# A change to a kernel

A Trainium2 kernel in raw Bass. Each change is traced through the code before it is run; then its result is given, and at the end why.

## The inputs

From the reference program:

~~~python
D_MODEL = 1024
BATCH = 1
SEQ = 256
DEPTH = 1
CHUNK = 64
MIX_WIDTH = D_MODEL
ATT_WIDTH = D_MODEL // 2
HD = 64
N_Q = ATT_WIDTH // HD
N_KV = 2
GROUP = N_Q // N_KV
ML_WIDTH = MIX_WIDTH - ATT_WIDTH
ML_H = 4
ML_D = ML_WIDTH // ML_H
CONV_W = 4
ROPE_THETA = 10000.0
ATT_Q_W = N_Q * HD
ATT_KV_W = N_KV * HD
IN_SIZES = (ATT_Q_W, ATT_KV_W, ATT_KV_W, ML_WIDTH, ML_WIDTH, ML_WIDTH, ML_WIDTH, ML_H, ML_H)
IN_WIDTH = ATT_Q_W + 2 * ATT_KV_W + 4 * ML_WIDTH + 2 * ML_H
N_MEM = 256
MEM_HEADS = 4
MEM_HD = D_MODEL // MEM_HEADS
N_EXPERTS = 32
TOP_K = 4
D_FF = D_MODEL
SWIGLU_LIMIT = 7.0
SWIGLU_ALPHA = 1.702
MOE_BLOCK = 256
DEEPNORM_ALPHA = (2.0 * DEPTH) ** 0.25
DEEPNORM_BETA = (8.0 * DEPTH) ** -0.25
LN_EPS = 1e-5
kernel_name = 'hybrid_swa_mlstm_moe_encoder_layer'
_drawn_inputs = setup_inputs
def setup_inputs(seed: int = 0) -> dict:
    key = jax.random.key(seed)
    ks = iter(jax.random.split(key, 32))
    nrm = lambda shape: jax.random.normal(next(ks), shape, jnp.float32)
    L = DEPTH
    beta = DEEPNORM_BETA
    col_scale = np.concatenate([
        np.ones(ATT_Q_W + ATT_KV_W), np.full(ATT_KV_W, beta),
        np.ones(2 * ML_WIDTH), np.full(ML_WIDTH, beta), np.ones(ML_WIDTH + 2 * ML_H)]).astype(np.float32)
    return {
        'x': nrm((BATCH, SEQ, D_MODEL)),
        'mem': nrm((BATCH, N_MEM, D_MODEL)),
        'w_in': nrm((L, D_MODEL, IN_WIDTH)) * (D_MODEL ** -0.5) * jnp.asarray(col_scale),
        'conv_w': nrm((L, CONV_W, 2 * ML_WIDTH)) * (CONV_W ** -0.5),
        'conv_b': 0.02 * nrm((L, 2 * ML_WIDTH)),
        'attn_sinks': 0.5 * nrm((L, N_Q)),
        'b_igate': 0.1 * nrm((L, ML_H)),
        'b_fgate': jnp.linspace(3.0, 6.0, ML_H)[None, :] + 0.1 * nrm((L, ML_H)),
        'mlstm_norm_w': 1.0 + 0.02 * nrm((L, ML_WIDTH)),
        'w_out': nrm((L, MIX_WIDTH, D_MODEL)) * (MIX_WIDTH ** -0.5) * beta,
        'ln1_g': 1.0 + 0.02 * nrm((L, D_MODEL)),
        'ln1_b': 0.02 * nrm((L, D_MODEL)),
        'w_cq': nrm((L, D_MODEL, D_MODEL)) * (D_MODEL ** -0.5),
        'w_ck': nrm((L, D_MODEL, D_MODEL)) * (D_MODEL ** -0.5),
        'w_cv': nrm((L, D_MODEL, D_MODEL)) * (D_MODEL ** -0.5) * beta,
        'w_co': nrm((L, D_MODEL, D_MODEL)) * (D_MODEL ** -0.5) * beta,
        'ln2_g': 1.0 + 0.02 * nrm((L, D_MODEL)),
        'ln2_b': 0.02 * nrm((L, D_MODEL)),
        'w_router': nrm((L, D_MODEL, N_EXPERTS)) * (D_MODEL ** -0.5),
        'b_router': 0.01 * nrm((L, N_EXPERTS)),
        'w_gu': nrm((L, N_EXPERTS, D_MODEL, 2 * D_FF)) * (D_MODEL ** -0.5) * beta,
        'b_gu': 0.02 * nrm((L, N_EXPERTS, 2 * D_FF)),
        'w_down': nrm((L, N_EXPERTS, D_FF, D_MODEL)) * (D_FF ** -0.5) * beta,
        'b_down': 0.02 * nrm((L, N_EXPERTS, D_MODEL)),
        'ln3_g': 1.0 + 0.02 * nrm((L, D_MODEL)),
        'ln3_b': 0.02 * nrm((L, D_MODEL)),
    }
def setup_inputs(seed=0):
    import zlib
    import numpy as np
    out = dict(_drawn_inputs(seed))
    spreads = {}
    factors = {'conv_b': 8.0,
     'attn_sinks': 56.068,
     'b_igate': 64.0,
     'mlstm_norm_w': 23.522,
     'b_router': 7.414,
     'b_gu': 8.0,
     'b_down': 6.277,
     'ln3_g': 8.03,
     'ln3_b': 7.986}
    for name, (base, spread) in spreads.items():
        noise = np.random.default_rng([zlib.crc32(name.encode()), seed]).standard_normal(out[name].shape)
        drawn = base * np.exp(spread * noise) if base else spread * noise
        out[name] = __import__('jax').numpy.asarray(drawn.astype(out[name].dtype))
    for name, factor in factors.items():
        out[name] = (out[name] * factor).astype(out[name].dtype)
    return out
~~~

## The kernel

This version passes the check below. Parts that the changes do not touch are left out, as marked.

~~~python
from contextlib import ExitStack
import concourse.bass as bass
from concourse import mybir
F32 = mybir.dt.float32
BF16 = mybir.dt.bfloat16
I32 = mybir.dt.int32
U32 = mybir.dt.uint32
ALU = mybir.AluOpType
ACT = mybir.ActivationFunctionType
AX_X = mybir.AxisListType.X
P = 128
D = 1024
SEQ = 256
TT = SEQ // P
KT = D // P
CHUNK = 64
NCHUNK = SEQ // CHUNK
HD = 64
N_Q = 8
N_KV = 2
GROUP = N_Q // N_KV
ML_W = 512
ML_H = 4
# ... lines 24 to 34 left out
BIG = 1.0e30
C_AQ, C_AK, C_MQ, C_MK, C_MV, C_MO, C_GATE = 0, 512, 768, 1280, 1792, 2304, 2816
VG = 136
KV_W = P + VG
HEAD = 4
# ... lines 40 to 42 left out
Q = D // GROUPS
MAX_PASSES = N_EXP + (SEQ * TOP_K) // (SLOTS + 1) + 2
EXP_CHUNKS = 6
UNROLL = 2
LOOPS = N_EXP // UNROLL
SLOT = 4096
# ... lines 49 to 54 stand in the diff
UNITS_PER_EXPERT = EXP_CHUNKS // 2
UNIT_SLOT = [6, 4, 0, 8, 10, 2]
FILL_ORDER = [(0, 2), (0, 0), (0, 1), (0, 4), (0, 5), (0, 3), (1, 1), (1, 2), (1, 0), (1, 4), (1, 5), (1, 3)]
E_TRI, E_COS, E_SIN, E_NEG, E_POS, E_PAR = 0, 128, 384, 640, 768, 896
# ... lines 59 to 63 left out
def front_slot(piece):
    n = PIECES.index(piece)
    return n % FRONT_SLOTS, n // FRONT_SLOTS + (n % FRONT_SLOTS > 0)
def layer_program(nc, x, xT, memT, w_kv, w_mq, w_in, conv_p, early, early_par, late, w_out, ln_p, ln2_cols, w_cq, w_ck, w_cv, w_co,
                  w_router, b_router, w_gu, b_gu, w_down, b_down, out):
    with ExitStack() as ctx:
        def sb(name, shape, dt=F32):
            return ctx.enter_context(nc.sbuf_tensor(name, shape, dt))
        def sem(name):
            return ctx.enter_context(nc.semaphore(name))
        ring = sb("ring", [P, RING * SLOT])
        res = sb("res", [P, TT, D])
# ... lines 76 to 81 left out
        wk = sb("wk", [P, 3424])
        psum = [ctx.enter_context(nc.psum_tensor(f"bank{i}", [P, 512], F32)) for i in range(8)]
        def slot_words(i):
            return ring[:, i * SLOT:(i + 1) * SLOT]
        half = SLOT // 2
        S6, S7, S8, S9, S10, S11 = (slot_words(i) for i in range(6, 12))
# ... lines 88 to 90 left out
        memT_sb = S9[:, half:SLOT].rearrange("p (k t) -> p k t", k=KT)
        qbuf = S10[:, 0:half]
        early_c = S10[:, half:half + E_W]
        xk = S11[:, 0:half].rearrange("p (k t) -> p k t", k=KT)
        tT = xk
        lnp = S11[:, half:SLOT]
        ln3p = S6[:, 0:2 * D]
        normal_rows, rstd_last = S6[:, 2 * D:3 * D], S6[:, 3 * D:3 * D + P]
        aqT = qbuf[:, 0:1024].rearrange("p (m t) -> p m t", m=4)
# ... lines 100 to 107 left out
        prob = S6[:, 0:2048].rearrange("p (t h k) -> p t h k", t=TT, h=N_Q)
# ... lines 109 to 114 left out
        qrot = S6[:, 3072:4096].rearrange("p (m t) -> p m t", m=4)
        masked = S6[:, 3072:4096].rearrange("p (t h s) -> p t h s", t=TT, h=ML_H)
        mkT = S7[:, 0:1024].rearrange("p (m t) -> p m t", m=4)
        mv1 = S7[:, 1024:2056].rearrange("p (t h d) -> p t h d", t=TT, h=ML_H)
        sigo = S7[:, 2056:3080].rearrange("p (t n) -> p t n", t=TT)
        akT = S7[:, 3080:3080 + CHUNK + SEQ]
        akrot = S7[:, 3400:3400 + SEQ]
        tri = early_c[:, E_TRI:E_TRI + P]
        cosT, sinT = early_c[:, E_COS:E_COS + SEQ], early_c[:, E_SIN:E_SIN + SEQ]
        negm, posm = early_c[:, E_NEG:E_NEG + P], early_c[:, E_POS:E_POS + P]
        sinks, bgate, normw = (early_c[:, E_PAR:E_PAR + 8], early_c[:, E_PAR + 8:E_PAR + 16],
# ... lines 126 to 156 left out
        co_quarter = [[slot_words(front_slot(nm)[0])[:, half * h:half * h + half].rearrange("p (k n) -> p k n", k=KT // 2) for nm in ("co1", "co0")]
# ... lines 158 to 160 left out
        co_s4_rest = wk[:, 2976:3360].rearrange("p (k t) -> p k t", k=KT // 2 - 1)
        co_t1 = lnp.rearrange("p (k n) -> p k n", k=KT // 2)
# ... lines 163 to 168 stand in the diff
        xg = wk[:, 0:256].rearrange("p (b g s) -> p b g s", b=2, g=GROUPS)
        xg_second = sm[:, 0:256].rearrange("p (b g s) -> p b g s", b=2, g=GROUPS)
# ... lines 171 to 176 left out
        ucl = wk[:, 1408:1408 + Q]
        act = ucl
# ... lines 179 to 185 stand in the diff
        others = wk[:, 448:512].rearrange("p (t e) -> p t e", t=TT)
        shift = wk[:, 384:448].rearrange("p (t e) -> p t e", t=TT)
# ... lines 188 to 232 left out
        amax = sm[:, 172:188].rearrange("p (t h) -> p t h", t=TT)
        asum = sm[:, 188:204].rearrange("p (t h) -> p t h", t=TT)
        asnk = sm[:, 204:220].rearrange("p (t h) -> p t h", t=TT)
# ... lines 236 to 242 left out
        epsc = sm[:, 298:299]
# ... lines 244 to 246 left out
        slot_landed = {i: sem(f"slot_landed{i}") for i in (*range(FRONT_SLOTS), *range(FRONT_SLOTS, RING, 2))}
# ... lines 248 to 253 stand in the diff
        conv_landed, bgu_landed = sem("conv_landed"), sem("bgu_landed")
# ... lines 255 to 262 left out
        decay_ready, sraw_ready, wts_ready, num_ready = sem("decay_ready"), sem("sraw_ready"), sem("wts_ready"), sem("num_ready")
        sig_ready, qk_ready = sem("sig_ready"), sem("qk_ready")
        fm_ready, dmin_ready, hvar_ready, hln_ready, hm_ready = sem("fm_ready"), sem("dmin_ready"), sem("hvar_ready"), sem("hln_ready"), sem("hm_ready")
        rope_ready, krot_ready, qrot_ready = sem("rope_ready"), sem("krot_ready"), sem("qrot_ready")
        sco_ready, sco_read, pmax_ready, pexp_ready, prob_ready = sem("sco_ready"), sem("sco_read"), sem("pmax_ready"), sem("pexp_ready"), sem("prob_ready")
# ... lines 268 to 281 left out
        bdown_split, bdown_moved = sem("bdown_split"), sem("bdown_moved")
# ... lines 283 to 288 left out
        num_read, tail_step = sem("num_read"), sem("tail_step")
        dve_step, act_step, pool_step = sem("dve_step"), sem("act_step"), sem("pool_step")
# ... lines 291 to 295 left out
        def slot_view(s, n):
            return slot_words(s)[:, 0:KT * n].rearrange("p (k n) -> p k n", k=KT)
        SOURCE = {"mk": (w_in, C_MK, 512), "mo": (w_in, C_MO, 512), "mv": (w_in, C_MV, 512),
                  "aq": (w_in, C_AQ, 512)}
        for nm, w in (("ck", w_ck), ("wo", w_out), ("cv", w_cv), ("cq", w_cq), ("co", w_co)):
            for i in range(2):
                SOURCE[f"{nm}{i}"] = (w, 512 * i, 512)
# ... lines 303 to 309 stand in the diff
        pair_taken = [sem("pair_taken0"), sem("pair_taken1")]
        taken = {u: pair_taken[i % 2] for i, u in enumerate(UNITS)}
        TAKEN_BEFORE = {u: sum(TAKES[w] for w in UNITS[i % 2:i:2]) for i, u in enumerate(UNITS)}
        def unit_banks(u):
            p_ = PAIR_COUNT[u][0]
            return psum[2 * p_], psum[2 * p_ + 1]
        def wait_unit(eng, u):
            eng.wait_ge(pair_ready[PAIR_COUNT[u][0]], PAIR_COUNT[u][1])
        def wait_piece_used(eng, piece):
            if piece == "cv0":
# ... lines 320 to 325 stand in the diff
                eng.wait_ge(wo_product, 7)
            elif piece in ("cq0", "cq1"):
                eng.wait_ge(cq_product, 7)
            else:
                wait_unit(eng, piece)
        def wait_taken(eng, u):
            eng.wait_ge(taken[u], TAKEN_BEFORE[u] + TAKES[u])
        block = ctx.enter_context(nc.Block())
        @block.sync
        def _(sp):
            kv_w = slot_view(0, KV_W)
            for i in range(HEAD):
                kk = slice(HEAD_K * i, HEAD_K * i + HEAD_K)
                sp.dma_start(xk[:, kk, :], xT[:, kk, :]).then_inc(head_landed[i], 16)
                sp.dma_start(kv_w[:, kk, :], w_kv[:, kk, :]).then_inc(head_landed[i], 16)
            def load_piece(n, piece):
                if n >= FRONT_SLOTS:
                    wait_piece_used(sp, PIECES[n - FRONT_SLOTS])
# ... lines 344 to 360 stand in the diff
                landed = unit_landed[e * UNITS_PER_EXPERT + c // 2] if c % 2 else slot_landed[chunk_slot(e, c)]
                sp.dma_start(slot_words(chunk_slot(e, c)), src[:, (c % 2) * SLOT:(c % 2) * SLOT + SLOT]).then_inc(landed, 16)
# ... lines 363 to 366 left out
            for n in range(UNROLL * EXP_CHUNKS):
# ... lines 368 to 371 left out
                if n < RING:
                    if s < FRONT_SLOTS:
                        wait_piece_used(sp, PIECES[max(i for i in range(len(PIECES)) if i % FRONT_SLOTS == s)])
# ... lines 375 to 413 left out
            def load_in_pieces(e, u, i, used):
                at = UNIT_SLOT[u * UNITS_PER_EXPERT + i]
                src = w_gu[bass.ds(e, 1), i].rearrange("o p n -> (o p) n") if i < 2 else w_down[bass.ds(e, 1)].rearrange("o p n -> (o p) n")
                for h in range(2):
                    sp.wait_ge(chunk_used[2 * i + h], used)
                    sp.nop(nofuse=True)
                    landed = unit_landed[u * UNITS_PER_EXPERT + i] if h else slot_landed[at]
# ... lines 421 to 442 left out
            sp.dma_start(out[P:2 * P, 512:D], res[:, 1, 512:D]).then_inc(stored, 16)
            sp.wait_ge(final_ready, 2)
            sp.dma_start(out[0:P, 512:D], normal_rows[:, 512:D]).then_inc(stored, 16)
            sp.wait_ge(stored, 32 * TT)
        @block.gpsimd
        def _(pool):
            steps_done = [0]
            def link(ins):
                steps_done[0] += 1
                ins.then_inc(pool_step, 1)
                pool.wait_ge(pool_step, steps_done[0])
# ... lines 454 to 465 left out
            link(nc.gpsimd.tensor_copy(bgu3[low, :], bgu_rest[low, :]))
# ... lines 467 to 472 stand in the diff
            link(nc.gpsimd.tensor_copy(bdown_parts[low, :], bdown_rest[low, :]))
            link(nc.gpsimd.tensor_tensor(bdown_raw[low, :], bdown_rest[low, :], bdown_parts[low, :], ALU.subtract))
            link(nc.gpsimd.tensor_copy(bdown_parts[low, :], bdown_raw[low, :]))
            nc.gpsimd.memset(lnm, 0.0).then_inc(bdown_split, 1)
# ... lines 477 to 482 left out
            pool.wait_ge(memT_landed, 16)
            for i in range(2):
                s, n = front_slot(f"cv{i}")
                pool.wait_ge(slot_landed[s], 16 * n)
# ... lines 487 to 494 left out
            wait_taken(pool, "cvA")
# ... lines 496 to 511 left out
        def _(pe):
            mm = nc.tensor.matmul
            def open_unit(u):
                i = UNITS.index(u)
                if i > 1:
                    wait_taken(pe, UNITS[i - 2])
                return unit_banks(u)
            def close_unit(u, ins):
                ins.then_inc(pair_ready[PAIR_COUNT[u][0]], 1)
            def landed(piece):
                s, n = front_slot(piece)
                pe.wait_ge(slot_landed[s], 16 * n)
                return slot_view(s, SOURCE[piece][2])
            def project_T(u, rhs, between=None):
                banks = open_unit(u)
                halves = None
                if u == "mq":
                    pe.wait_ge(mq_half, 16)
                    halves = slot_words(front_slot(u)[0]).rearrange("p (h k n) -> p h k n", h=2, k=KT)
                else:
                    w = landed(u)
                for m in range(4):
                    if between and m == 3:
                        between()
                    if u == "mq" and m == 2:
                        pe.wait_ge(slot_landed[front_slot(u)[0]], 16)
                    for k in range(KT):
                        cols = halves[:, m // 2, k, (m % 2) * P:(m % 2) * P + P] if u == "mq" else w[:, k, m * P:(m + 1) * P]
                        ins = mm(banks[m // 2][:, (m % 2) * 256:(m % 2) * 256 + 256], cols, rhs[:, k, :],
                                 start=k == 0, stop=k == KT - 1)
# ... lines 542 to 556 stand in the diff
            b0, b1 = open_unit("akav")
            w = slot_view(0, KV_W)
            for k in range(KT):
                if k % HEAD_K == 0:
                    pe.wait_ge(head_landed[k // HEAD_K], 32)
                mm(b0[:, 0:SEQ], w[:, k, 0:P], xk[:, k, :], start=k == 0, stop=k == KT - 1)
                for t in range(TT):
                    ins = mm(b1[:, VG * t:VG * t + VG], xk[:, k, t * P:(t + 1) * P], w[:, k, P:KV_W], start=k == 0 and t == 0, stop=k == KT - 1,
                             skip_group_check=True)
# ... lines 566 to 573 left out
            def turn_parts(n):
                pe.wait_ge(parts_ready, n)
                mm(psum[7][0:ROWS, 0:P], value_parts, ident_b, start=True, stop=True).then_inc(turned, 1)
            def spread_rows(n):
                pe.wait_ge(rows_ready, 2 * n)
                for t in range(TT):
                    ins = mm(psum[5 + t][:].rearrange("p (h s) -> p h s", h=ML_H), ones_b[0:ROWS, :], row_parts[:, t], start=True, stop=True)
                ins.then_inc(crow_ready, 1)
# ... lines 582 to 599 stand in the diff
                    if t == 0:
                        ins = mm(o, decay[:, 0, h, :], mv1[:, 0, h, :], start=True, stop=True)
                    else:
# ... lines 603 to 628 stand in the diff
                    ins = nc.tensor.transpose(psum[4 + 2 * t + h // 4][:, (h % 4) * P:(h % 4) * P + P], prob[:, t, h, :], ident)
                ins.then_inc(pT_ready, 1)
            pe.wait_ge(hm_ready, 2)
            b = open_unit("hmT")
            for t in range(TT):
                for h in range(ML_H):
# ... lines 635 to 646 left out
            wait_taken(pe, "hmT")
            landed("wo0")
            landed("wo1")
            X, Y, Z = psum[4], psum[5], psum[6]
            quarter_product(X, mixed[0][0], wo_quarter[0][0]).then_inc(wo_product, 1)
            wait_taken(pe, "pv")
# ... lines 653 to 694 left out
            X, Y, Z = psum[0], psum[1], psum[2]
# ... lines 696 to 745 left out
            X, Y, Z = psum[4], psum[5], psum[6]
# ... lines 747 to 824 left out
            def scatter(end=False):
                for t in range(TT):
                    for d in range(2):
                        r = slice(64 * d, 64 * d + 64)
                        ins = mm(psum[2 * t + d][:], scatT[r, t * P:(t + 1) * P], ysb[r, :], start=False, stop=end,
                                 skip_group_check=True)
# ... lines 831 to 1032 left out
        def _(act_e):
            steps_done = [0]
            af = nc.scalar.activation
            def link(ins):
                steps_done[0] += 1
                ins.then_inc(act_step, 1)
                act_e.wait_ge(act_step, steps_done[0])
            act_e.dma_start(convp[:], conv_p).then_inc(conv_landed, 16)
            act_e.wait_ge(head_landed[HEAD - 1], 32)
            act_e.dma_start(early_c[:, E_PAR:E_W], early_par.rearrange("(o n) -> o n", o=1).to_broadcast([P, E_W - E_PAR])).then_inc(par_landed, 16)
            act_e.wait_ge(zero_done, 2)
            EXP_LN = "natural_log_exp_and_others"
# ... lines 1045 to 1048 left out
            vals = unit_banks("akav")[1][:, 0:TT * VG].rearrange("p (t d) -> p t d", t=TT)[:, :, 0:P]
# ... lines 1050 to 1053 left out
            af(av[CHUNK:P, 2, :], vals[0:CHUNK, 1, :], ACT.Copy).then_inc(taken["akav"], 1)
            wait_taken(act_e, "akav")
            SWAP = [(32 * i, 32 * (i ^ 1)) for i in range(4)]
            for d, o in SWAP:
                af(akrot[d:d + 32, :], akT[o:o + 32, CHUNK:], ACT.Copy).then_inc(krot_ready, 1)
            act_e.wait_ge(slot_landed[front_slot("mq")[0]], 16)
            act_e.dma_start(late_c[:], late[:, 0:L_W]).then_inc(late_landed, 16)
# ... lines 1061 to 1067 stand in the diff
            wait_taken(act_e, "mq")
# ... lines 1069 to 1078 stand in the diff
                    row = psum[6][:, h * P:(h + 1) * P] if b == 1 else masked[:, s, h, :]
# ... lines 1080 to 1113 stand in the diff
                for stage, bank in zip(stages, unit_banks(u)):
                    af(stage, bank[:], ACT.Copy).then_inc(taken[u], 1)
            take_products("cvA", [values[0][0]])
            for t in range(TT):
                act_e.wait_ge(pT_ready, t + 1)
                for i in range(2):
                    af(probT[:, t, 4 * i:4 * i + 4, :], psum[4 + 2 * t + i][:].rearrange("p (h q) -> p h q", h=4), ACT.Copy).then_inc(pT_read, 1)
            take_T("pv", tT[:, 0:4])
            def rstd(first, t):
                act_e.wait_ge(var_ready, first + t + 1)
                link(af(lnt[:, 8 + t:9 + t], lag[:, t, 1:2], ACT.Ln, bias=epsc))
                af(lrs[:, t:t + 1], lnt[:, 8 + t:9 + t], ACT.Exp, scale=-0.5).then_inc(lnlog_ready, 1)
            def take_transposed(u, t, halves):
                wait_unit(act_e, u)
                for i in halves:
                    af(tT[:, 4 * i:4 * i + 4, t * P:(t + 1) * P], unit_banks(u)[i][:].rearrange("p (k t) -> p k t", k=4), ACT.Copy).then_inc(taken[u], 1)
            act_e.wait_ge(wo_product, 4)
            act_e.dma_start(lnp, ln_p[0:1].to_broadcast([P, 2 * D])).then_inc(ln_landed[0], 16)
# ... lines 1132 to 1233 left out
            af(rstd_last, ident, ACT.Copy, scale=lrs[:, 0:1]).then_inc(spread_ready, 1)
            for i in range(2):
                act_e.wait_ge(shifted, i + 1)
                af(normal_rows[:, 512 * i:512 * i + 512], psum[6 + i][:], ACT.Copy).then_inc(final_ready, 1)
        @block.vector
        def _(dve):
            steps_done = [0]
            v = nc.vector
            def link(ins):
                steps_done[0] += 1
                ins.then_inc(dve_step, 1)
# ... lines 1245 to 1250 stand in the diff
                                 bc(bgate.rearrange("p (o g) -> p o g", o=1), [P, TT, 8]), ALU.add))
            link(v.tensor_scalar(gneg, gi[:, :, 4:8], -1.0, None, ALU.mult))
            v.tensor_tensor(gneg, gneg, gi[:, :, 4:8], ALU.min).then_inc(exp1, 1)
            dve.wait_ge(zero_done, 2)
            v.tensor_copy(akT[:, CHUNK:], unit_banks("akav")[0][:, 0:SEQ]).then_inc(taken["akav"], 1)
# ... lines 1256 to 1291 left out
            def place(n):
                dve.wait_ge(turned, n)
                for t in range(TT):
                    v.tensor_tensor(row_parts[:, t], bc(psum[7][0:ROWS, 0:P].rearrange("p (o s) -> p o s", o=1), [ROWS, ML_H, P]),
                                    bc(row_mask[:, 4 * t:4 * t + 4].rearrange("p (h o) -> p h o", o=1), [ROWS, ML_H, P]), ALU.mult).then_inc(rows_ready, 1)
# ... lines 1297 to 1317 left out
            for i, (dst) in enumerate((mqT, mkT)):
                dve.wait_ge(sig_ready, i + 1)
# ... lines 1320 to 1333 stand in the diff
                ins = v.tensor_copy(den[:, j // 2, 2 * (j % 2):2 * (j % 2) + 2], psum[4 + j][:, 0:258].rearrange("p (h d) -> p h d", h=2)[:, :, P])
# ... lines 1335 to 1337 left out
            link(v.reciprocal(den, den))
            def scale_numerators(t):
                for h in range(ML_H):
                    v.tensor_scalar(hm[:, t, h, :], psum[4 + 2 * t + h // 2][:, (h % 2) * 129:(h % 2) * 129 + P], den[:, t, h:h + 1], None,
# ... lines 1342 to 1357 stand in the diff
            link(ins)
            for j in range(8):
# ... lines 1360 to 1379 stand in the diff
                ins = v.tensor_scalar(hm[:, j // ML_H, j % ML_H, :], hm[:, j // ML_H, j % ML_H, :], hag[:, j, 0:1], hrs[:, j:j + 1], ALU.subtract, ALU.mult)
            link(ins)
# ... lines 1382 to 1394 stand in the diff
            link(v.tensor_tensor(wo_t1, wo_quarter[0][1], wo_quarter[0][0], ALU.subtract))
            v.tensor_tensor(wo_t3, wo_quarter[1][1], wo_quarter[0][1], ALU.subtract)
            wait_unit(dve, "hmT")
            for i in range(2):
                v.tensor_copy(tT[:, 4 + 2 * i:6 + 2 * i, :], unit_banks("hmT")[i][:].rearrange("p (m t) -> p m t", m=2)).then_inc(taken["hmT"], 1)
# ... lines 1400 to 1404 left out
            def normalise(t, first, ready):
                dve.wait_ge(ln_landed[0], 16)
                par = lnp
# ... lines 1408 to 1424 left out
            X, Y, Z = psum[4], psum[5], psum[6]
# ... lines 1426 to 1534 left out
            X, Y, Z = psum[4], psum[5], psum[6]
# ... lines 1536 to 1729 left out
            def link(ins):
                tail[0] += 1
                ins.then_inc(tail_step, 1)
                dve.wait_ge(tail_step, tail[0])
# ... lines 1734 to 1797 left out
    aq = w_in[0][:, :C_AK].reshape(D, N_KV, GROUP, HD).transpose(0, 2, 1, 3).reshape(D, C_AK)
# ... lines 1799 to 1819 left out
~~~

## The check

Each version is built for the chip and then run in the instruction-level simulator with its race detector on. The run must end, and the outputs must be finite and agree with the reference within bounds. A version can fail by a data race, a semaphore race, a deadlock, NaN or inf, wrong values, a read of memory that it has not written, or a refusal by the build. The simulator fills memory that was never written with NaN and refuses most reads of bytes that still belong to an earlier tile.

## Change 1, to the kernel above

~~~diff
--- before.py
+++ after.py
@@ -49,6 +49,7 @@
 RING = 12
 FRONT_SLOTS = 6
 PIECES = ["akav", "mq", "mk", "mo", "mv", "aq", "ck0", "ck1", "cv1", "wo0", "wo1", "cv0", "cq0", "cq1", "co0", "co1"]
+LOAD_ORDER = ["mq", "mk", "aq", "ck0", "mo", "mv", "ck1", "cv1", "cv0", "cq0", "wo0", "wo1", "cq1", "co1"]
 LATE_PIECE, LATE_AT = "co0", 1
 RANK_AT = [0, 1] + [2 + i for i in (21, 11, 10, 12, 16, 3, 23, 5, 18, 8, 19, 26, 13, 27, 6, 7, 9, 4, 25, 15, 1, 24, 22, 0, 20, 14, 2, 17, 29, 28)]
 HEAVY_AT = RANK_AT.index(UNROLL)
@@ -163,6 +164,14 @@
         co_t2, co_t3, co_t4 = co_quarter[0][0], co_quarter[0][1], co_quarter[1][0]
         cv_t3 = slot_words(front_slot("cv1")[0])[:, 0:half].rearrange("p (k n) -> p k n", k=KT // 2)
         cv_b22 = slot_words(front_slot("cv1")[0])[:, half:SLOT].rearrange("p (k n) -> p k n", k=KT // 2)
+        x_quarter = [[xk[:, 4 * h:4 * h + 4, t * P:t * P + P] for h in range(2)] for t in range(TT)]
+        mo_quarter = [[slot_words(front_slot(nm)[0])[:, half * h:half * h + half].rearrange("p (k n) -> p k n", k=KT // 2) for nm in ("mo", "mv")]
+                      for h in range(2)]
+        mo_s1, mo_s2, mo_s3, mo_s4 = (w.rearrange("p (k t) -> p k t", k=KT // 2)
+                                      for w in (wk[:, 2048:2560], wk[:, 2560:3072], lnp[:, 0:512], lnp[:, 512:1024]))
+        mo_t1 = res[:].rearrange("p t (k n) -> p (t k) n", n=512)
+        mo_t2 = wk[:, 0:2048].rearrange("p (k n) -> p k n", k=KT // 2)
+        mo_t3, mo_t4 = mo_quarter[0][1], mo_quarter[1][0]
         values = [[memV[:, t, 512 * i:512 * i + 512] for i in range(2)] for t in range(TT)]
         bgu_raw = S9[:, 0:half]
         bgu_rest = S8[:, 0:half]
@@ -179,7 +188,7 @@
         sgm = wk[:, 1664:1664 + Q]
         actT = wk[:, 1920:1920 + 2 * P].rearrange("p (b g s) -> p b g s", b=2, g=GROUPS)
         bdown_parts = wk[:, 1152:1152 + D // 2].bitcast(BF16)
-        bdown_raw, bdown_rest = S9[:, 0:D], S8[:, 0:D]
+        bdown_raw, bdown_rest = S9[:, D:2 * D], S8[:, 0:D]
         bias_w = wk[:, 0:256].rearrange("p (k e) -> p k e", k=KT)
         router_sums, router_rows = wk[:, 256:320], wk[:, 320:384]
         rstd_diag = wk[:, 1664:1664 + P]
@@ -248,6 +257,8 @@
         cq_product, cq_sums, cq_copied, cq_added = sem("cq_product"), sem("cq_sums"), sem("cq_copied"), sem("cq_added")
         sums_ready, third_ready, values_ready = sem("sums_ready"), sem("third_ready"), sem("values_ready")
         wo_product, wo_sums, wo_added = sem("wo_product"), sem("wo_sums"), sem("wo_added")
+        mo_product, mo_rows, mo_sums, mo_copied, mo_added, mo_out = (sem("mo_product"), sem("mo_rows"), sem("mo_sums"), sem("mo_copied"),
+                                                                     sem("mo_added"), sem("mo_out"))
         x_landed, memT_landed = sem("x_landed"), sem("memT_landed")
         head_landed = [sem(f"head_landed{i}") for i in range(HEAD)]
         early_landed, par_landed, late_landed = sem("early_landed"), sem("par_landed"), sem("late_landed")
@@ -303,7 +314,7 @@
         def chunk_slot(u, c):
             return UNIT_SLOT[u * UNITS_PER_EXPERT + c // 2] + c % 2
         front_loads = [len(range(s, len(PIECES), FRONT_SLOTS)) - (s == 0) if s < FRONT_SLOTS else 0 for s in range(RING)]
-        UNITS = ["akav", "mq", "mk", "mo", "mv", "aq", "ck0", "ck1", "cvA", "hmT", "pv",
+        UNITS = ["akav", "mq", "mk", "aq", "ck0", "ck1", "cvA", "hmT", "pv",
                  "cvB0", "cvB1", "cvB2", "x1T0", "x1T1", "cvC", "oT0", "oT1", "x2T0", "x2T1", "logit"]
         PAIR_COUNT = {u: (i % 2, i // 2 + 1) for i, u in enumerate(UNITS)}
         TAKES = {u: {"mq": 4, "mk": 4, "cvA": 1, "cvB2": 1, "cvC": 3, "x2T1": 1}.get(u, 2) for u in UNITS}
@@ -320,6 +331,8 @@
                 wait_unit(eng, "cvC")
             elif piece == "cv1":
                 wait_unit(eng, "cvB2")
+            elif piece in ("mo", "mv"):
+                eng.wait_ge(mo_product, 7)
             elif piece in ("co0", "co1"):
                 eng.wait_ge(co_product, 6 + int(piece[-1]))
             elif piece in ("wo0", "wo1"):
@@ -344,17 +357,15 @@
                 w, c0, width = SOURCE[piece]
                 s, _ = front_slot(piece)
                 sp.dma_start(slot_view(s, width), columns(w, c0, width)).then_inc(slot_landed[s], 16)
-            for n, piece in enumerate(PIECES):
-                if n == 0 or piece == LATE_PIECE:
-                    continue
+            for piece in LOAD_ORDER:
                 if piece == "mq":
                     mq_words = slot_words(front_slot("mq")[0])
                     sp.dma_start(mq_words[:, 0:half], w_mq[:, 0:half]).then_inc(mq_half, 16)
                     sp.dma_start(mq_words[:, half:SLOT], w_mq[:, half:SLOT]).then_inc(slot_landed[front_slot("mq")[0]], 16)
                     sp.dma_start(early_c[:, 0:E_PAR], early).then_inc(early_landed, 16)
                     continue
-                load_piece(n, piece)
-                if n == 3:
+                load_piece(PIECES.index(piece), piece)
+                if piece == "aq":
                     sp.dma_start(memT_sb, memT.rearrange("(k p) t -> p k t", p=P)).then_inc(memT_landed, 16)
             def load_piece_of_expert(e, c):
                 src = w_gu[e, c // 2] if c < 4 else w_down[e]
@@ -467,6 +478,7 @@
             link(nc.gpsimd.tensor_tensor(bgu_raw[low, :], bgu_rest[low, :], bgu3[low, :], ALU.subtract))
             nc.gpsimd.tensor_copy(bgu3[low, :], bgu_raw[low, :]).then_inc(bgu_split, 1)
             pool.wait_ge(bdown_landed, 48)
+            pool.wait_ge(mo_product, 5)
             link(nc.gpsimd.tensor_copy(bdown_parts, bdown_raw))
             link(nc.gpsimd.tensor_tensor(bdown_rest, bdown_raw, bdown_parts, ALU.subtract))
             nc.gpsimd.tensor_copy(bdown_parts[N_EXP:2 * N_EXP, :], bdown_rest[N_EXP:2 * N_EXP, :])
@@ -542,15 +554,6 @@
                     if m == 3:
                         close_unit(u, ins)
                 return ins
-            def project(u, lhs, between=None):
-                banks = open_unit(u)
-                w = landed(u)
-                for t in range(TT):
-                    for k in range(KT):
-                        if between and t == 1 and k == 5:
-                            between()
-                        ins = mm(banks[t][:], lhs[:, k, t * P:(t + 1) * P], w[:, k, :], start=k == 0, stop=k == KT - 1)
-                close_unit(u, ins)
             pe.wait_ge(zero_done, 1)
             for _ in range(10):
                 mm(psum[7][:, 0:P], ones, ones, start=True, stop=True)
@@ -582,18 +585,53 @@
             project_T("mk", xk, between=lambda: turn_parts(1))
             pe.wait_ge(late_landed, 32)
             spread_rows(1)
-            project("mo", xk, between=lambda: turn_parts(2))
+            project_T("aq", xk, between=lambda: turn_parts(2))
             spread_rows(2)
-            project("mv", xk)
+            pe.wait_ge(memT_landed, 16)
+            project_T("ck0", memT_sb)
             pe.wait_ge(qk_ready, 2)
             pe.wait_ge(decay_ready, 12)
             for b, (s, t) in enumerate(((0, 0), (0, 1), (1, 1))):
                 for h in range(ML_H):
                     ins = mm(psum[5 + b][:, h * P:(h + 1) * P], mkT[:, h, s * P:(s + 1) * P], mqT[:, h, t * P:(t + 1) * P], start=True, stop=True)
             ins.then_inc(sraw_ready, 1)
-            project_T("aq", xk)
+            def quarter_product(bank, rows, cols, fresh=True):
+                for k in range(KT // 2):
+                    ins = mm(bank[:], rows[:, k, :], cols[:, k, :], start=fresh and k == 0, stop=k == KT // 2 - 1, skip_group_check=True)
+                return ins
+            landed("mo")
+            X, Y, Z = psum[2], psum[3], psum[0]
+            wait_taken(pe, "aq")
+            quarter_product(X, x_quarter[0][0], mo_quarter[0][0]).then_inc(mo_product, 1)
+            pe.wait_ge(rope_ready, 2)
             pe.wait_ge(wts_ready, 3)
-            wait_taken(pe, "mv")
+            for t in range(TT):
+                for h in range(N_Q):
+                    g = h // GROUP
+                    for par in range(2):
+                        c = 2 * t + par
+                        o = psum[4 + 2 * t + h // 4][64 * par:64 * par + 64, (h % 4) * P:(h % 4) * P + P]
+                        r = 64 * g
+                        ins = mm(o, aqT[r:r + 64, h % 4, c * CHUNK:(c + 1) * CHUNK], akT[r:r + 64, c * CHUNK:c * CHUNK + P], start=True, stop=True)
+                ins.then_inc(sco_ready, 1)
+            quarter_product(Y, x_quarter[0][1], mo_quarter[1][0]).then_inc(mo_product, 1)
+            landed("mv")
+            pe.wait_ge(mo_rows, 2)
+            pe.wait_ge(mo_sums, 1)
+            pe.wait_ge(mo_copied, 1)
+            quarter_product(X, mo_s2, mo_t2, fresh=False).then_inc(mo_product, 1)
+            wait_taken(pe, "ck0")
+            quarter_product(Z, mo_s1, mo_t1).then_inc(mo_product, 1)
+            pe.wait_ge(mo_sums, 2)
+            pe.wait_ge(mo_copied, 2)
+            quarter_product(X, mo_s3, mo_t3, fresh=False).then_inc(mo_product, 1)
+            pe.wait_ge(mo_copied, 3)
+            quarter_product(Z, mo_s4, mo_quarter[1][1], fresh=False).then_inc(mo_product, 1)
+            pe.wait_ge(mo_sums, 3)
+            pe.wait_ge(mo_added, 2)
+            quarter_product(X, x_quarter[1][1], mo_t4, fresh=False).then_inc(mo_product, 1)
+            pe.wait_ge(sco_read, 4)
+            pe.wait_ge(mo_added, 3)
             for t in range(TT):
                 for h in range(ML_H):
                     o = psum[4 + 2 * t + h // 2][:, (h % 2) * 129:(h % 2) * 129 + 129]
@@ -603,26 +641,11 @@
                         mm(o, decay[:, 1, h, :], mv1[:, 0, h, :], start=True, stop=False)
                         ins = mm(o, decay[:, 2, h, :], mv1[:, 1, h, :], start=False, stop=True)
             ins.then_inc(num_ready, 1)
-            pe.wait_ge(memT_landed, 16)
-            project_T("ck0", memT_sb)
-            pe.wait_ge(rope_ready, 2)
-            pe.wait_ge(num_read, 8)
-            for t in range(TT):
-                for h in range(N_Q):
-                    g = h // GROUP
-                    for par in range(2):
-                        c = 2 * t + par
-                        o = psum[4 + 2 * t + h // 4][64 * par:64 * par + 64, (h % 4) * P:(h % 4) * P + P]
-                        r = 64 * g
-                        ins = mm(o, aqT[r:r + 64, h % 4, c * CHUNK:(c + 1) * CHUNK], akT[r:r + 64, c * CHUNK:c * CHUNK + P], start=True, stop=True)
-                ins.then_inc(sco_ready, 1)
+            pe.wait_ge(mo_out, 1)
             project_T("ck1", memT_sb)
-            def quarter_product(bank, rows, cols, fresh=True):
-                for k in range(KT // 2):
-                    ins = mm(bank[:], rows[:, k, :], cols[:, k, :], start=fresh and k == 0, stop=k == KT // 2 - 1, skip_group_check=True)
-                return ins
             cv0, cv1 = landed("cv0"), landed("cv1")
             close_unit("cvA", quarter_product(open_unit("cvA")[0], memT_sb[:, 0:4, 0:P], cv0[:, 0:4, :]))
+            pe.wait_ge(num_read, 8)
             for t in range(TT):
                 pe.wait_ge(prob_ready, t + 1)
                 for h in range(N_Q):
@@ -1061,7 +1084,6 @@
             act_e.dma_start(strict, late[:, L_STRICT:L_STRICT + P]).then_inc(late_landed, 16)
             for i in range(3):
                 act_e.dma_start(bgu_raw[N_EXP * i:N_EXP * (i + 1), :], b_gu).then_inc(bgu_landed, 16)
-            act_e.dma_start(res[:], x.rearrange("(t p) n -> p t n", p=P)).then_inc(x_landed, 16)
             act_e.dma_start(router_w, w_router.rearrange("(k p) n -> p k n", p=P)).then_inc(router_landed, 16)
             act_e.dma_start(brow[:], b_router.rearrange("(o n) -> o n", o=1).to_broadcast([P, N_EXP])).then_inc(router_landed, 16)
             act_e.dma_start(sm[:, 300:300 + 2 * KT], ln2_cols).then_inc(router_landed, 16)
@@ -1069,10 +1091,12 @@
             af(sigq[:, 0:4], mqT, ACT.Sigmoid).then_inc(sig_ready, 1)
             wait_taken(act_e, "mk")
             af(sigq[:, 4:8], mkT, ACT.Sigmoid).then_inc(sig_ready, 1)
-            wait_unit(act_e, "mo")
-            for t in range(TT):
-                af(sigo[:, t, :], unit_banks("mo")[t][:], ACT.Sigmoid).then_inc(taken["mo"], 1)
             nc.scalar.preload_act_table_set(EXP_LN)
+            def take_T(u, dst, which=(0, 1)):
+                wait_unit(act_e, u)
+                for i in which:
+                    af(dst[:, 2 * i:2 * i + 2, :], unit_banks(u)[i][:].rearrange("p (m t) -> p m t", m=2), ACT.Copy).then_inc(taken[u], 1)
+            take_T("aq", aqT)
             act_e.wait_ge(mask_ready, TT)
             for b, s in enumerate((0, 0, 1)):
                 for h in range(ML_H):
@@ -1080,34 +1104,42 @@
                     af(decay[:, b, h, :], row, ACT.Exp, bias=csrc[:, s, h:h + 1], scale=-1.0).then_inc(decay_ready, 1)
             act_e.wait_ge(fm_ready, 1)
             af(dmin, fm, ACT.Exp, scale=-1.0).then_inc(dmin_ready, 1)
-            wait_unit(act_e, "mv")
-            for t in range(TT):
-                af(mv1[:, t, :, 0:P], unit_banks("mv")[t][:].rearrange("p (h d) -> p h d", h=ML_H), ACT.Copy).then_inc(taken["mv"], 1)
+            act_e.wait_ge(decay_ready, 12)
+            wait_taken(act_e, "aq")
+            for d, o in SWAP:
+                af(qrot[d:d + 32], aqT[o:o + 32], ACT.Copy).then_inc(qrot_ready, 1)
             act_e.wait_ge(bgu_split, 1)
             for i in range(3):
                 act_e.dma_start(bdown_raw[N_EXP * i:N_EXP * (i + 1), :], b_down).then_inc(bdown_landed, 16)
-            def take_T(u, dst, which=(0, 1)):
-                wait_unit(act_e, u)
-                for i in which:
-                    af(dst[:, 2 * i:2 * i + 2, :], unit_banks(u)[i][:].rearrange("p (m t) -> p m t", m=2), ACT.Copy).then_inc(taken[u], 1)
-            take_T("aq", aqT)
-            wait_taken(act_e, "aq")
-            for d, o in SWAP:
-                af(qrot[d:d + 32], aqT[o:o + 32], ACT.Copy).then_inc(qrot_ready, 1)
-            act_e.wait_ge(bdown_split, 1)
             take_T("ck0", memK[:, 0:4])
+            def copy_values(t, bank):
+                af(mv1[:, t, :, 0:P], bank[:].rearrange("p (h d) -> p h d", h=ML_H), ACT.Copy).then_inc(mo_copied, 1)
+            act_e.wait_ge(mo_product, 1)
+            af(sigo[:, 0, :], psum[2][:], ACT.Copy).then_inc(mo_copied, 1)
             for t in range(TT):
                 act_e.wait_ge(sco_ready, t + 1)
                 for i in range(2):
                     af(prob[:, t, 4 * i:4 * i + 4, :], psum[4 + 2 * t + i][:].rearrange("p (h k) -> p h k", h=4), ACT.Copy,
                        scale=float(HD) ** -0.5).then_inc(sco_read, 1)
+            for t in range(TT):
+                act_e.wait_ge(pmax_ready, t + 1)
+                af(prob[:, t], prob[:, t], ACT.Exp).then_inc(pexp_ready, 1)
+                af(asnk[:, t], asnk[:, t], ACT.Exp).then_inc(pexp_ready, 1)
+            act_e.wait_ge(mo_product, 3)
+            copy_values(0, psum[2])
+            act_e.wait_ge(mo_product, 4)
+            act_e.dma_start(res[:], x.rearrange("(t p) n -> p t n", p=P)).then_inc(x_landed, 16)
+            copy_values(1, psum[0])
+            nc.scalar.preload_act_table(ACT.Sigmoid)
+            act_e.wait_ge(mo_product, 7)
+            af(sigo[:, 1, :], psum[2][:], ACT.Sigmoid).then_inc(mo_out, 1)
+            act_e.wait_ge(mo_added, 1)
+            af(sigo[:, 0, :], sigo[:, 0, :], ACT.Sigmoid).then_inc(mo_out, 1)
+            nc.scalar.preload_act_table_set(EXP_LN)
             act_e.wait_ge(hvar_ready, 1)
             link(af(lnt[:, 0:8], hag[:, :, 1], ACT.Ln, bias=epsc))
             af(hrs, lnt[:, 0:8], ACT.Exp, scale=-0.5).then_inc(hln_ready, 1)
-            for t in range(TT):
-                act_e.wait_ge(pmax_ready, t + 1)
-                af(prob[:, t], prob[:, t], ACT.Exp).then_inc(pexp_ready, 1)
-                af(asnk[:, t], asnk[:, t], ACT.Exp).then_inc(pexp_ready, 1)
+            act_e.wait_ge(bdown_split, 1)
             take_T("ck1", memK[:, 4:8])
             def take_products(u, stages):
                 wait_unit(act_e, u)
@@ -1245,6 +1277,13 @@
                 dve.wait_ge(dve_step, steps_done[0])
             def bc(ap, shape):
                 return ap.to_broadcast(shape)
+            for i in range(HEAD):
+                dve.wait_ge(head_landed[i], 32)
+            v.tensor_tensor(mo_s1, x_quarter[1][0], x_quarter[1][1], ALU.add)
+            link(v.tensor_tensor(mo_s3, x_quarter[0][0], x_quarter[1][0], ALU.subtract))
+            v.tensor_tensor(mo_s2, mo_s1, x_quarter[0][0], ALU.subtract).then_inc(mo_rows, 1)
+            dve.wait_ge(mo_rows, 1)
+            v.tensor_tensor(mo_s4, x_quarter[0][1], mo_s2, ALU.subtract).then_inc(mo_rows, 1)
             dve.wait_ge(par_landed, 16)
             wait_unit(dve, "akav")
             link(v.tensor_tensor(gi, unit_banks("akav")[1][:, 0:TT * VG].rearrange("p (t g) -> p t g", t=TT)[:, :, P:VG],
@@ -1320,14 +1359,61 @@
                 v.tensor_tensor(dst, dst, sigq[:, 4 * i:4 * i + 4], ALU.mult).then_inc(qk_ready, 1)
             dve.wait_ge(crow_ready, 2)
             rows_plus(posm, mask_ready)
-            wait_taken(dve, "mo")
-            for t in range(TT):
-                ins = v.tensor_tensor(sigo[:, t, :], sigo[:, t, :], normw, ALU.mult)
-            link(ins)
+            for nm in ("mo", "mv"):
+                s, n = front_slot(nm)
+                dve.wait_ge(slot_landed[s], 16 * n)
+            link(v.tensor_tensor(mo_t1, mo_quarter[0][1], mo_quarter[0][0], ALU.subtract))
+            v.tensor_tensor(mo_t2, mo_quarter[1][1], mo_t1, ALU.subtract).then_inc(mo_sums, 1)
+            v.tensor_tensor(mo_t3, mo_quarter[1][1], mo_quarter[0][1], ALU.subtract).then_inc(mo_sums, 1)
+            cos4, sin4 = (bc(c.rearrange("p (o t) -> p o t", o=1), [P, 4, SEQ]) for c in (cosT, sinT))
+            wait_taken(dve, "aq")
+            dve.wait_ge(krot_ready, 4)
+            dve.wait_ge(qrot_ready, 4)
+            v.tensor_tensor(akrot, akrot, sinT, ALU.mult)
+            v.tensor_tensor(akT[:, CHUNK:], akT[:, CHUNK:], cosT, ALU.mult)
+            v.tensor_tensor(aqT, aqT, cos4, ALU.mult)
+            link(v.tensor_tensor(qrot, qrot, sin4, ALU.mult))
+            v.tensor_tensor(aqT, aqT, qrot, ALU.add).then_inc(rope_ready, 1)
+            v.tensor_tensor(akT[:, CHUNK:], akT[:, CHUNK:], akrot, ALU.add).then_inc(rope_ready, 1)
             dve.wait_ge(sraw_ready, 1)
             for b in range(3):
                 v.scalar_tensor_tensor(out=decay[:, b], in0=psum[5 + b][:].rearrange("p (h t) -> p h t", h=ML_H), scalar=float(P) ** -0.5,
                                        in1=decay[:, b], op0=ALU.mult, op1=ALU.mult).then_inc(wts_ready, 1)
+            def newton(y, var, n, tmp):
+                link(v.tensor_tensor(tmp, y, y, ALU.mult))
+                link(v.scalar_tensor_tensor(out=tmp, in0=var, scalar=epsc, in1=tmp, op0=ALU.add, op1=ALU.mult))
+                link(v.tensor_scalar(tmp, tmp, -0.5, 1.5, ALU.mult, ALU.add))
+                return v.tensor_tensor(y, y, tmp, ALU.mult)
+            def window_softmax(t):
+                dve.wait_ge(sco_read, 2 * t + 2)
+                if t == 0:
+                    link(v.memset(prob[0:CHUNK, 0, :, 0:CHUNK], -BIG))
+                link(v.reduce_max(amax[:, t], prob[:, t], AX_X))
+                link(v.tensor_tensor(amax[:, t], amax[:, t], sinks, ALU.max))
+                v.tensor_tensor(asnk[:, t], sinks, amax[:, t], ALU.subtract)
+                v.tensor_tensor(prob[:, t], prob[:, t], bc(amax[:, t].rearrange("p (h o) -> p h o", o=1), [P, N_Q, P]), ALU.subtract).then_inc(pmax_ready, 1)
+            window_softmax(0)
+            window_softmax(1)
+            dve.wait_ge(mo_product, 2)
+            dve.wait_ge(mo_sums, 1)
+            v.tensor_tensor(mo_t4, mo_quarter[1][0], mo_t2, ALU.subtract).then_inc(mo_sums, 1)
+            dve.wait_ge(mo_copied, 1)
+            v.tensor_tensor(sigo[:, 0, :], sigo[:, 0, :], psum[3][:], ALU.add).then_inc(mo_added, 1)
+            for t in range(TT):
+                dve.wait_ge(pexp_ready, 2 * t + 2)
+                link(v.reduce_sum(asum[:, t], prob[:, t], AX_X))
+                link(v.tensor_tensor(asum[:, t], asum[:, t], asnk[:, t], ALU.add))
+                link(v.reciprocal(asum[:, t], asum[:, t]))
+                v.tensor_tensor(prob[:, t], prob[:, t], bc(asum[:, t].rearrange("p (h o) -> p h o", o=1), [P, N_Q, P]), ALU.mult).then_inc(prob_ready, 1)
+            def add_values(t, bank):
+                vals = mv1[:, t, :, 0:P]
+                v.tensor_tensor(vals, vals, bank[:].rearrange("p (h d) -> p h d", h=ML_H), ALU.add).then_inc(mo_added, 1)
+            dve.wait_ge(mo_product, 5)
+            dve.wait_ge(mo_copied, 3)
+            add_values(1, psum[2])
+            dve.wait_ge(mo_product, 6)
+            dve.wait_ge(mo_copied, 2)
+            add_values(0, psum[0])
             dve.wait_ge(num_ready, 1)
             dve.wait_ge(dmin_ready, 1)
             for j in range(4):
@@ -1342,16 +1428,6 @@
                                     ALU.mult).then_inc(num_read, 1)
             scale_numerators(0)
             scale_numerators(1)
-            cos4, sin4 = (bc(c.rearrange("p (o t) -> p o t", o=1), [P, 4, SEQ]) for c in (cosT, sinT))
-            wait_taken(dve, "aq")
-            dve.wait_ge(krot_ready, 4)
-            dve.wait_ge(qrot_ready, 4)
-            v.tensor_tensor(akrot, akrot, sinT, ALU.mult)
-            v.tensor_tensor(akT[:, CHUNK:], akT[:, CHUNK:], cosT, ALU.mult)
-            v.tensor_tensor(aqT, aqT, cos4, ALU.mult)
-            link(v.tensor_tensor(qrot, qrot, sin4, ALU.mult))
-            v.tensor_tensor(aqT, aqT, qrot, ALU.add).then_inc(rope_ready, 1)
-            v.tensor_tensor(akT[:, CHUNK:], akT[:, CHUNK:], akrot, ALU.add).then_inc(rope_ready, 1)
             dve.wait_ge(num_read, 8)
             for j in range(8):
                 ins = v.bn_stats(hst[:, j, :], hm[:, j // ML_H, j % ML_H, :])
@@ -1360,20 +1436,10 @@
                 ins = v.bn_aggr(hag[:, j, :], hst[:, j, :])
             ins.then_inc(hvar_ready, 1)
             dve.wait_ge(hvar_ready, 1)
-            def newton(y, var, n, tmp):
-                link(v.tensor_tensor(tmp, y, y, ALU.mult))
-                link(v.scalar_tensor_tensor(out=tmp, in0=var, scalar=epsc, in1=tmp, op0=ALU.add, op1=ALU.mult))
-                link(v.tensor_scalar(tmp, tmp, -0.5, 1.5, ALU.mult, ALU.add))
-                return v.tensor_tensor(y, y, tmp, ALU.mult)
-            def window_softmax(t):
-                dve.wait_ge(sco_read, 2 * t + 2)
-                if t == 0:
-                    link(v.memset(prob[0:CHUNK, 0, :, 0:CHUNK], -BIG))
-                link(v.reduce_max(amax[:, t], prob[:, t], AX_X))
-                link(v.tensor_tensor(amax[:, t], amax[:, t], sinks, ALU.max))
-                v.tensor_tensor(asnk[:, t], sinks, amax[:, t], ALU.subtract)
-                v.tensor_tensor(prob[:, t], prob[:, t], bc(amax[:, t].rearrange("p (h o) -> p h o", o=1), [P, N_Q, P]), ALU.subtract).then_inc(pmax_ready, 1)
-            window_softmax(0)
+            dve.wait_ge(mo_out, 2)
+            for t in range(TT):
+                ins = v.tensor_tensor(sigo[:, t, :], sigo[:, t, :], normw, ALU.mult)
+            link(ins)
             dve.wait_ge(hln_ready, 1)
             link(newton(hrs, hag[:, :, 1], 8, nwt[:, 0:8]))
             for j in range(8):
@@ -1382,13 +1448,6 @@
             for t in range(TT):
                 hv = hm[:, t].rearrange("p h d -> p (h d)")
                 v.tensor_tensor(hv, hv, sigo[:, t, :], ALU.mult).then_inc(hm_ready, 1)
-            window_softmax(1)
-            for t in range(TT):
-                dve.wait_ge(pexp_ready, 2 * t + 2)
-                link(v.reduce_sum(asum[:, t], prob[:, t], AX_X))
-                link(v.tensor_tensor(asum[:, t], asum[:, t], asnk[:, t], ALU.add))
-                link(v.reciprocal(asum[:, t], asum[:, t]))
-                v.tensor_tensor(prob[:, t], prob[:, t], bc(asum[:, t].rearrange("p (h o) -> p h o", o=1), [P, N_Q, P]), ALU.mult).then_inc(prob_ready, 1)
             for piece in ("wo0", "wo1"):
                 s, n = front_slot(piece)
                 dve.wait_ge(slot_landed[s], 16 * n)
~~~

### Trace

1. The diff, hunk by hunk.
 - `LOAD_ORDER` is new, a DMA order apart from PIECES.
 - New views: `x_quarter` on xk, `mo_quarter` on slots of mo and mv, `mo_s1`, `mo_s2` on wk[2048:3072], `mo_s3`, `mo_s4` on lnp[0:1024], `mo_t1` on res, `mo_t2` on wk[0:2048], `mo_t3`, `mo_t4` in place.
 - `bdown_raw` moves from S9[0:D] to S9[D:2D].
 - Six `mo_*` semaphores.
 - UNITS loses mo and mv.
 - `wait_piece_used` for mo and mv waits mo_product 7.
 - SP loop follows LOAD_ORDER; memT goes after aq.
 - Pool waits `mo_product` 5 before writing bdown_parts.
 - PE: `project` removed; aq, ck0 moved up; a seven-product Strassen-like block; scores before numerators.
 - ACT: the x load into res is moved, sigmoids moved, take_T moved.
 - DVE: sums, rope, softmax and norm reordered.

2. Slots. PIECES index modulo 6: akav 0, mq 1, mk 2, mo 3, mv 4, aq 5, ck0 0, ck1 1, cv1 2, wo0 3, wo1 4, cv0 5, cq0 0, cq1 1, co0 2, co1 3. LOAD_ORDER per slot: slot 0 ck0, cq0; slot 1 mq, ck1, cq1; slot 2 mk, cv1; slot 3 mo, wo0, co1; slot 4 mv, wo1; slot 5 aq, cv0. Order within each slot matches PIECES, so `16 * n` from front_slot still names the right load. For slot 0 n is 0 for akav, 1 for ck0; slot 2 co0 is late, as before.

3. Does the SP queue block? Waits in order: ck0 waits akav unit; mo and mv need none; ck1 waits unit mq; cv1 waits mk; cv0 waits aq; cq0 waits unit ck0; wo0 and wo1 wait mo_product 7; cq1 waits ck1; co1 waits wo_product 7. Nothing before wo0 depends on wo0. The seven products need mo, mv, ck0 landed and memT, all loaded earlier. cvA needs cv0, cv1, loaded before. No cycle on SP.

4. Unit banks. UNITS: akav 0 (pair 0), mq 1 (pair 1), mk 2 (0), aq 3 (1), ck0 4 (0), ck1 5 (1), cvA 6 (0), hmT 7 (1), pv 8 (0), cvB0 9 (1), and so on. Previously cvA was index 8, pair 0, and hmT 9, pair 1: removing two keeps parity. pair_ready counts fall by one uniformly for later units, through PAIR_COUNT. TAKEN_BEFORE is computed the same way. aq: open waits mq's 4 taken. ck0: waits mk taken. ck1: waits aq taken; cvA waits ck0 taken.
 The product banks X = psum[2], Y = psum[3] are pair 1, between aq and ck1; Z = psum[0] is pair 0, between ck0 and cvA. `wait_taken(pe, "aq")` precedes X; `wait_taken(pe, "ck0")` precedes Z. ck1 opens after `mo_out` 1 only; is the last reader of bank 2 finished? mo_out's increments: first sigo[:,1] from psum[2], then sigo[:,0]. ACT queue is in order, and the first increment comes with the bank read. Bank 3 is read by DVE for mo_added 1; PE waited mo_added 3. cvA writes pair 0 bank 0: read by add_values(0) which is mo_added 3. Waited.

5. The algebra. A = x_quarter[t][h], B = mo_quarter[h][c], where column 0 is mo and 1 is mv. Is it Strassen–Winograd? S1 = A10+A11, S2 = S1−A00, S3 = A00−A10, S4 = A01−S2. T1 = B01−B00, T2 = B11−T1, T3 = B11−B01, T4 = B10−T2 where the standard T4 is T2−B10. P1 = A00B00 in X, P2 = A01B10 in Y. C00 = P1+P2: sigo[0] = copy of X plus Y. X += S2·T2: U2. Z = S1·T1 (P5). mv row 0 is C01 = U2 + S1T1 + S4·B11. mv row 1 is C11 = U2 + S3T3 + P5. C10 = U2 + S3T3 − A11·T4std = + A11·(B10−T2). Bank X after S2T2 is copied to values 0; Z after P5 copied to values 1; X after S3T3 added to values 1: C11 right. Z after += S4·B11 is P5+S4B11, added to values 0 = U2+that: right. X += A11·mo_t4: C10 = mo row 1 right, taken into sigo[:,1] through Sigmoid. quarter index: mo_quarter[h][nm]; comprehension lists nm inside and h outside, so [h][nm]. mo_t4 is written in mo_quarter[1][0]; mo_t3 in mo_quarter[0][1], cleared below.

6. Orders on in-place sums. mo_t3 = B11−B01 overwrites B01, which mo_t1 read: t1 was linked before. mo_t2 reads mo_t1, linked. t4 overwrites B10, read by PE product 2; DVE waits mo_product 2. B10 = mo rows half, fine. t4 reads mo_t2, with `mo_sums` 1 waited. mo_sums is incremented by DVE only: t2 →1, t3 →2, t4 →3. PE waits 1, 2, 3. B00 is read by product 1 only and not overwritten.

7. Accumulation flags. X opens with start at k 0, then later products with fresh=False accumulate on set bits. Between, ACT copies X (mo_copied 1) and PE waits that before product 3. mo_copied: sigo copy 1; copy_values(0) 2; copy_values(1) 3. Product 4 is Z, needing nothing of copy 2. Product 5 writes X after mo_copied 2. Product 6 writes Z after mo_copied 3. Product 7 writes X after mo_added 2. mo_added: sigo 1, add_values(1, psum[2]) 2, add_values(0) 3. Right. Do other starts clear banks 0, 2, 3 meanwhile? Scores write 4–7. So no.

8. Product 1 on X with stop=True at the last k and then more accumulation: skip_group_check is set, as in the other quarter products.

9. mo_rows: DVE. `mo_s1` unlinked, then s3 linked: does the link cover s1? The link waits on the later instruction's step; DVE is strict FIFO, and completion of s3 follows s1. s2 reads s1, fine. s4 waits mo_rows 1. The PE waits mo_rows 2 before products 3 on; s1 and s3 finished earlier. x_quarter is xk, head_landed each 32 from two DMAs: waited.

10. wk and lnp overlaps. mo_s1, s2 in wk[2048:3072], mo_t2 in wk[0:2048]. Who else holds wk at this stage? bdown_parts does (wk[1152:1664]) — Pool waits mo_product 5 before bdown_parts; t2 is read by product 3 and by DVE's t4. t4's read of mo_t2 (wk[0:2048]) is after mo_product 2, while Pool's write awaits only mo_product 5. Does product 5 imply t4 done? Product 5 waits mo_sums 2 and mo_copied 2; t4 is mo_sums 3. So is Pool's write of bdown_parts, wk[1152:1664], ordered after t4's read of wk[1152:1664]? t4 comes on DVE after window_softmax(1), which waits sco_read 4. mo_copied 2 is ACT's copy_values(0), which in ACT's queue follows the two Exp loops waiting pmax_ready 2; pmax_ready 2 is incremented by the last instruction of window_softmax(1) on DVE, before t4. t4 itself is next and needs mo_product 2, mo_sums 1. So after pmax_ready 2 t4 may start, and nothing in the ACT → PE chain waits for it.

11. Does Pool have another tie to t4? Pool also waits bdown_landed 48, whose DMAs ACT issues after bgu_split 1; neither touches t4. bdown_landed can be complete early. Does `wait_ge(mo_product, 5)` get a path otherwise? Product 5 also waits mo_sums 2 (t1..t3), and product 4 wait_taken ck0 is ACT. In DVE order t4 precedes the mo_added 1 add, but mo_added is awaited only before product 7 (mo_added 2). The ACT chain: `mo_product 3` then copy_values(0) on mo_product 3. Product 3 waits mo_rows 2, mo_sums 1, mo_copied 1. So no release by t4 reaches mo_product 5.
 The chain is ACT: Exp of prob[:,1] after pmax_ready 2, Exp asnk, copy_values(0), then PE product 5, then Pool. That takes longer than t4 by far, but a race detector goes by ordering. Does the Exp's wait help? pmax_ready is on the instruction before t4. No.

12. Correct step 11 for exact overlap: mo_t2 = wk[:, 0:2048] covers partition 0–127, columns 0–2047; bdown_parts = wk[:, 1152:1152+512] bitcast BF16, columns 1152–1663. Overlap is real, and `link(nc.gpsimd.tensor_copy(bdown_parts, bdown_raw))` writes it across all its partitions. t4 reads mo_t2 in full. A WAR pair on two engines with no semaphore path. Could a hidden Pool line between help? The hunk's context is contiguous from `pool.wait_ge(bdown_landed, 48)` to the copy, so only earlier Pool lines (454–465) could, and these belong to the bgu split that precedes bgu_split 1, itself before the scores' copies on ACT; waiting there for t4 would hang, since ACT waits bgu_split before sco_read. None closes it.

13. The remaining places. Is res free for mo_t1? ACT's x load into res waits mo_product 4, which reads mo_t1; DVE read it in t2, before mo_sums 1, which product 3 waited. Closed. lnp is loaded at wo_product 4, after product 6. bgu3 and mo_s1 places lie on left-out lines. mv1's ones column is unseen.
 bdown_raw at S9[D:2D]: bgu_raw is S9[0:2048], read by Pool before bgu_split; ACT waits it.

14. prob and masked: prob S6[0:2048], masked S6[3072:4096], qrot the same words; ACT waits decay_ready 12 before writing qrot, so the masked reads are finished. aqT is in qbuf (S10), whose others are unseen. wts banks 5–7 are read by wts_ready 3 before scores write 4–7. Numerators wait sco_read 4. pT writes wait num_read 8. Deadlock check: PE product 3 needs mo_sums 1, before rope on DVE; DVE's rope before sraw; score needs rope_ready 2, fine; ACT's bgu_split and take_T ck0 precede sco_read without needing later PE work. No cycle.

15. Forecast. No deadlock, wrong algebra or PSUM reuse fault is found. The one open pair is Pool's write of `bdown_parts` against DVE's read of `mo_t2` in the `mo_t4` line: Pool's `mo_product` 5 covers product 3's read but not that DVE read, as `mo_sums` 3 is awaited only before product 7. A detector that goes by semaphore order would report it whatever the timing; one going by overlap in time may miss it. A data race is the likeliest outcome.

Verdict before the run: it fails with a data race (chance of passing: 36 in 100).

### Result

The version failed with a data race.

~~~text
RaceCondition: Single-core race (core 0)
WRITE(wk) without proper synchronization with prior op READ(wk) which is DVE instruction #94, but this WRITE is only synchronized with DVE instructions through #93.
Prior Instruction I-3298 : DVE TensorTensor wait:S[mo_sums]>=1 out=[dt.float32@ring_set+14336:[[49152, 128], [1, 2048]]] in=[dt.float32@ring_set+14336:[[49152, 128], [1, 2048]], dt.float32@wk_set:[[3424, 128], [1, 2048]]] op=AluOpType.subtract  update:S[mo_sums]++1
Current Instruction I-497 :  PL TensorCopy wait:S[mo_product]>=5 out=[dt.bfloat16@wk_set+2304:[[6848, 128], [1, 1024]]] in=[dt.float32@ring_set+37888:[[49152, 128], [1, 1024]]]  update:S[pool_step]++1
~~~

## Trying a fix

Steps 10 to 12 found it: I-3298 is the `mo_t4` line, DVE #94, reading `mo_t2`; I-497 is Pool's first `bdown_parts` write, ordered only through #93. Pool needs `mo_sums` 3, t4's own increment, while `mo_product` 5 still guards product 3's read.

~~~diff
--- before.py
+++ after.py
@@ -480,4 +480,5 @@
             pool.wait_ge(bdown_landed, 48)
             pool.wait_ge(mo_product, 5)
+            pool.wait_ge(mo_sums, 3)
             link(nc.gpsimd.tensor_copy(bdown_parts, bdown_raw))
             link(nc.gpsimd.tensor_tensor(bdown_rest, bdown_raw, bdown_parts, ALU.subtract))
~~~

Count 3 is reached only when the `mo_t4` instruction completes, so all of Pool's writes to `bdown_parts` follow its read of `mo_t2`. No cycle arises: `mo_t4` needs products and the window softmax, while ACT awaits `bdown_split` only after `mo_out`. The remaining risk is a second race behind this one in reordered work whose views stand on left-out lines. Chance of passing: 66 in 100.

The patched version passed the check.

The pass confirms that one added wait removes the reported race and leaves no other fault that the check sees; the patched version was not run on a chip. The patch cures the fault and keeps the whole change. It gives up only Pool's freedom to write `bdown_parts` while the `mo_t4` subtract still reads. The printed code shows no further place to mend.

## Why change 1 failed

The rule is that a writer which reuses words that other engines read must be ordered after every such earlier read, on each of those engines, by its own wait or through a chain of other waits. Here `mo_t2`, new in this change, has two kinds of reader: PE's third product and DVE's `mo_t4` subtract. `mo_product` 5 covers only the first, and `mo_sums` 3 covers the second. Before the change `mo_t2` did not exist, so the `bdown_parts` writes had no such reads to wait for.

Chip, not run: the overview page of the Trainium skill calls unsynced concurrent access to the same memory a real hazard, and in the failing version no semaphore holds the write back until that read is done. If it landed first, `mo_t4` would be wrong. Whether it ever would is a matter of timing, which was not measured.

The trace in hindsight. The forecast was right. Step 10 decided it, by finding the shared words and the chain that ends one DVE instruction before the `mo_t4` subtract. Steps 11 and 12 confirm it.

Step 6 is false in "B00 is read by product 1 only": the DVE subtract that makes `mo_t1` also reads `mo_quarter[0][0]`; nothing overwrites it before `mo_product` 7, so no conclusion changes. Step 11 is too narrow in saying that `mo_added` "is awaited only before product 7": PE also waits `mo_added` 3 before the numerators and ACT waits `mo_added` 1 after `mo_product` 7, both too late to order Pool's write. Step 13 is false in putting the place of `mo_s1` on left-out lines: the diff prints it as `wk[:, 2048:2560]`. Step 11's "That takes longer than t4 by far" was not measured, and the forecast does not rest on it.

Step 12's claim about Pool's hidden lines leans on left-out lines, and step 13 leaves `bgu3` and the ones column of `mv1` unseen. The pass of the patched version shows that the check found no fault there.

To carry over. When new scratch aliases a buffer that another engine later writes, list every reader of the scratch and check that the writer's wait covers each one; a product count that covers the PE's read need not cover a DVE read of the same words.
